# A change to a kernel

A Trainium2 kernel in raw Bass. Each change is traced through the code before it is run; then its result is given, and at the end why.

## The inputs

From the reference program:

~~~python
D_MODEL = 1024
BATCH = 1
SEQ = 1024
DEPTH = 1
GRID_W = 64
CTX_LEN = 256
N_BRANCH = 4
CONF_D = 512
CONF_K = 31
SSD_D = 768
SSD_HEADS = 12
SSD_HEAD_DIM = 64
SSD_GROUPS = 4
SSD_HPG = SSD_HEADS // SSD_GROUPS
SSD_STATE = 128
SSD_CONV_K = 3
SSD_CHUNK = 128
SSD_BC = SSD_GROUPS * SSD_STATE
SSD_XBC = SSD_D + 2 * SSD_BC
SSD_PROJ = SSD_D + SSD_XBC + 2 * SSD_HEADS
HY_D = 512
HY_ORDER = 2
HY_SHORT_K = 3
HY_EMB = 33
HY_BANDS = (HY_EMB - 1) // 2
HY_HID = 64
HY_N_FILT = HY_ORDER * 2 * HY_D
HY_MIN_DECAY = math.log(1e-2) / 1.5
HY_MAX_DECAY = math.log(1e-2) / 0.3
SC_D = 512
SC_K = 3
OFF_A = 0
OFF_B = OFF_A + 2 * CONF_D
OFF_C = OFF_B + SSD_PROJ
OFF_D = OFF_C + 3 * HY_D
OFF_G = OFF_D + 3 * SC_D
PROJ_TOTAL = OFF_G + N_BRANCH * D_MODEL
MOE_GROUPS = 4
MOE_EPG = 8
MOE_EXPERTS = MOE_GROUPS * MOE_EPG
MOE_TOP_K = 2
MOE_FF = 512
MOE_BLOCK = 128
DN_ALPHA = (2 * DEPTH) ** 0.25
DN_BETA = (8 * DEPTH) ** -0.25
LN_EPS = 1e-5
F32 = jnp.float32
~~~

The reference program's inputs, by name, type and shape:

~~~text
x: float32 [1, 1024, 1024]
c: float32 [1, 1024]
ctx: float32 [1, 256, 1024]
c_ctx: float32 [1024]
w_mod: float32 [1, 1024, 6144]
b_mod: float32 [1, 6144]
ln_g: float32 [1, 2, 1024]
ln_b: float32 [1, 2, 1024]
w_in: float32 [1, 1024, 10776]
conf_dw_w: float32 [1, 31, 512]
conf_dw_b: float32 [1, 512]
conf_ln_g: float32 [1, 512]
conf_ln_b: float32 [1, 512]
ssd_conv_w: float32 [1, 3, 1792]
ssd_conv_b: float32 [1, 1792]
ssd_a_log: float32 [1, 2, 12]
ssd_dt_bias: float32 [1, 2, 12]
ssd_d: float32 [1, 12]
ssd_norm_g: float32 [1, 768]
hy_short_w: float32 [1, 3, 1536]
hy_short_b: float32 [1, 1536]
hy_w1: float32 [1, 33, 64]
hy_b1: float32 [1, 64]
hy_w2: float32 [1, 64, 64]
hy_b2: float32 [1, 64]
hy_freq: float32 [1, 2, 64]
hy_w3: float32 [1, 64, 2048]
hy_bias: float32 [1, 2, 512]
sc_conv_w: float32 [1, 3, 512]
w_branch_a: float32 [1, 512, 1024]
w_branch_b: float32 [1, 768, 1024]
w_branch_c: float32 [1, 512, 1024]
w_branch_d: float32 [1, 512, 1024]
w_out: float32 [1, 1024, 1024]
rt_group_w: float32 [1, 1024, 4]
rt_group_b: float32 [1, 4]
rt_expert_w: float32 [1, 1024, 32]
rt_expert_b: float32 [1, 32]
ex_w_gate: float32 [1, 32, 1024, 512]
ex_w_up: float32 [1, 32, 1024, 512]
ex_w_down: float32 [1, 32, 512, 1024]
~~~

## The kernel

This version passes the check below. Parts that the changes do not touch are left out, as marked.

~~~python
import math
from dataclasses import dataclass
from contextlib import ExitStack, contextmanager
import numpy as np
import concourse.bass as bass
from concourse import mybir
F32 = mybir.dt.float32
F32R = mybir.dt.float32r
I32 = mybir.dt.int32
ALU = mybir.AluOpType
ACT = mybir.ActivationFunctionType
AX = mybir.AxisListType
P = 128
D = 1024
T = 1024
KT = D // P
TT = T // P
CTX = 256
GRID_W = 64
# ... lines 20 to 22 left out
HEADS = 12
# ... lines 24 to 29 left out
HY_D = 512
# ... lines 31 to 33 left out
MOE_GROUPS = 4
MOE_EPG = 8
EXPERTS = MOE_GROUPS * MOE_EPG
FF = 512
ALPHA = 2.0 ** 0.25
# ... lines 39 to 41 left out
RING = 4
HALVES = ((0, 512), (512, 1024))
# ... lines 44 to 49 left out
HY_ORDER = 2
# ... lines 51 to 104 left out
ROW_AT, N_ROWS = places(ROWS)
# ... lines 106 to 162 left out
        self.eng, self.sem, self.start, self.steps = eng, sem, 0, 0
# ... lines 164 to 171 left out
        before, steps = self.start, self.steps
# ... lines 173 to 234 left out
class Kernel:
# ... lines 236 to 238 left out
        sb = self.resident(ctx)
        self.uT = sb("uT", [P, KT, T])
        self.uT_rest = twin(nc, "uT", [P, KT, T])
        self.spare = sb("spare", [P, KT, T])
# ... lines 243 to 249 left out
        self.ps = ctx.enter_context(nc.psum_tensor("ps", [P, 8, 512], F32))
    def resident(self, ctx):
        return lambda name, shape, dt=F32: ctx.enter_context(self.nc.sbuf_tensor(f"sb_{name}", shape, dt))
# ... lines 253 to 255 left out
    def const(self, name, i=0, n=None):
        at, end = CONST_AT[name]
        return self.consts[:, at + i:end if n is None else at + i + n]
# ... lines 259 to 262 left out
    def stage(self, name):
        nc, sems = self.nc, []
        with ExitStack() as ctx:
            def sb(n, shape, dt=F32):
                return ctx.enter_context(nc.sbuf_tensor(f"{name}_{n}", shape, dt))
            def sem(n):
                s = nc.alloc_semaphore(f"{name}_{n}")
                sems.append(s)
                return s
            yield sb, sem
            nc.clear_and_free_semaphores(sems)
            nc.all_engine_barrier()
    def split_product(self, slot, upper, x_rest, x_upper, out, cols, kt=KT, ready=None):
        lo, hi = cols
# ... lines 277 to 297 left out
        sb = k.resident(ctx)
# ... lines 299 to 303 left out
    nc, a, ring, ps = k.nc, k.a, k.ring, k.ps
# ... lines 305 to 321 left out
        filt_ready, folded, mags_ready, summed = sem("filt_ready"), sem("folded"), sem("mags_ready"), sem("summed")
# ... lines 323 to 327 left out
            def _(sp):
                sp.dma_start(cc[:, :, :], a["ccT"]).then_inc(cc_in, 16)
                for dst, src in ((featT[:, :], a["featT"]), (w1[:, :], a["hy_w1"]), (k.cols[:, :], a["cols"]),
                                 (w2[:, :], a["hy_w2"])):
                    sp.dma_start(dst, src).then_inc(feat_in, 16)
                sp.dma_start(w3[:, :], a["hy_w3"]).then_inc(w3_in, 16)
                sp.dma_start(k.consts[:, :], a["consts"]).then_inc(consts_in, 16)
                sp.dma_start(deltas[:, :], a["neg_deltas"][0].partition_broadcast(P)).then_inc(deltas_in, 16)
                ring.stream(sp)
# ... lines 337 to 417 left out
            def _(pool):
                nc.gpsimd.memset(mag_sum[:, :, :, :], 0.0).then_inc(summed, 1)
                pool.wait_ge(summed, 1)
                for n, (t, o) in enumerate(halves):
                    pool.wait_ge(mags_ready, n + 1)
                    if n >= 2:
                        pool.wait_ge(summed, n)
                    nc.gpsimd.tensor_tensor(mag_sum[:, o, :, :], mag_sum[:, o, :, :], mags[:, n % 2, :, :],
                                            ALU.add).then_inc(summed, 1)
                pool.wait_ge(summed, len(halves) + 1)
# ... lines 428 to 475 left out
    nc, a, ring, ps = k.nc, k.a, k.ring, k.ps
# ... lines 477 to 480 left out
        bias = sb("bias", [1, HY_ORDER, HY_D])
# ... lines 482 to 503 left out
            def _(sp):
                sp.dma_start(bias[:, :, :].rearrange("p o c -> p (o c)"),
                             a["rows"][:, ROW_AT["hy_bias"][0]:ROW_AT["hy_bias"][1]]).then_inc(bias_in, 16)
                sp.dma_start(k.uT[:, :, :], a["xT"].rearrange("(k p) t -> p k t", p=P)).then_inc(x_in, 16)
                ring.stream(sp)
                store(sp, len(units) - 1, last_stored)
                for b in range(2):
                    sp.wait_ge(stored[b], 2 * 16 * len(range(b, len(units) - 1, 2)))
                sp.wait_ge(last_stored, 2 * 16)
# ... lines 513 to 548 left out
            def _(act):
                for n in range(len(units)):
                    sums_done(act, n)
                    if n >= 2:
                        act.wait_ge(sums_read, n - 1)
                    nc.scalar.copy(second[:, n % 2, :], ps[:, 4 * (n % 2) + 1, :]).then_inc(second_ready, 1)
                    for kt in split_at(n):
                        act.wait_ge(x_in, 16)
                        nc.scalar.activation(k.uT[:, kt, :], k.uT[:, kt, :], ACT.Identity, bias=k.mod[:, kt, 0:1],
                                             scale=k.mod[:, 8 + kt, 0:1]).then_inc(modulated, 1)
                        act.wait_ge(modulated, kt + 1)
                        nc.scalar.copy(k.uT_upper[:, kt, :], k.uT[:, kt, :]).then_inc(u_cast, 1)
# ... lines 561 to 588 left out
            def _(pool):
                for n in range(len(units) - 1):
                    store(pool, n, stored[n % 2])
# ... lines 592 to 607 left out
    for name, (lo, hi) in COL_AT.items():
# ... lines 609 to 612 left out
    rows = np.concatenate([ssd_dt_bias[0].ravel(), ssd_a_log[0].ravel(), ssd_d[0], hy_bias[0].ravel(),
                           rt_group_b[0], rt_expert_b[0], ln_g[0, 0], ln_b[0, 0], ln_g[0, 1], ln_b[0, 1],
                           b_mod[0, 2 * D:]])[None, :]
# ... lines 616 to 662 left out
    nc, a, ring, ps = k.nc, k.a, k.ring, k.ps
# ... lines 664 to 674 left out
        def banks(m):
            return 2 * (m % 2)
        with nc.Block() as block:
            @block.sync
            def _(sp):
                ring.stream(sp)
# ... lines 681 to 736 left out
            def _(v):
                ch = Chain(v, dve)
                ch.step(nc.vector.memset(line, 0.0))
                for m in range(2):
                    split_weights(k, None, v, base, m, upper, cast, w_split)
                for m in range(n):
                    src, dst = line[:, m % 2, :], conv[:, m % 2, :]
                    tap = [k.col("hy_short_w", m * 3 + i) for i in range(3)]
                    v.wait_ge(lined, m + 1)
                    if m >= 2:
                        v.wait_ge(shaped_ready, m - 1)
                    ch.step(nc.vector.tensor_scalar(dst, src[:, 0:T], tap[0], None, ALU.mult))
                    ch.wait()
                    ch.step(nc.vector.scalar_tensor_tensor(out=dst, in0=src[:, 1:T + 1], scalar=tap[1], in1=dst,
                                                           op0=ALU.mult, op1=ALU.add))
                    ch.wait()
                    nc.vector.scalar_tensor_tensor(out=dst, in0=src[:, 2:T + 2], scalar=tap[2], in1=dst,
                                                   op0=ALU.mult, op1=ALU.add).then_inc(convolved, 1)
                    if m + 2 < n:
                        split_weights(k, None, v, base, m + 2, upper, cast, w_split)
def ssd_scan_stages(k, merged):
    with ExitStack() as ctx:
        sb = k.resident(ctx)
# ... lines 760 to 765 left out
    nc, a, ring, ps = k.nc, k.a, k.ring, k.ps
# ... lines 767 to 786 left out
        bias, a_log = sb("bias", [P, H2]), sb("a_log", [P, H2])
# ... lines 788 to 802 left out
        def banks(m):
            return 3 * (m % 2)
# ... lines 805 to 831 left out
            def _(sp):
                sp.dma_start(uc[:, :, :], a["ctxT"].rearrange("(k p) t -> p k t", p=P)).then_inc(uc_in, 16)
                sp.dma_start(bias[:, :], k.row("dt_bias")).then_inc(small_in, 16)
                sp.dma_start(a_log[:, :], k.row("a_log")).then_inc(small_in, 16)
                ring.stream(sp)
                for m in range(items - 2, items):
                    store_z(sp, m, last_out)
                sp.wait_ge(rows_out, 32)
                for b in range(2):
                    sp.wait_ge(chan_out[b], 16 * sum(q % 2 == b for q in range(7, convs + 1)))
                    sp.wait_ge(tok_out[b], 16 * len(turn_order[:-2][b::2]))
                sp.wait_ge(last_out, 32)
# ... lines 844 to 1048 left out
                        ch.step(nc.vector.tensor_copy(heads(dt["total"]), tmp[:, :, :]))
                ch.wait()
            @block.gpsimd
            def _(pool):
                for m in range(1, items - 2):
                    if 6 < m <= convs:
                        pool.wait_ge(shaped_ready, m)
                        pool.dma_start(a["xbc_chan"][m - 7], shaped[:, m % 2, 0:T]).then_inc(chan_out[m % 2], 16)
                    if m == turning + 3:
                        pool.wait_ge(cum_split, 2)
                        for piece, src in enumerate((cum_up, cum_lo)):
                            pool.dma_start(a["cum_rows"][piece].rearrange("f r t -> r f t"),
                                           src[:, :, :].bitcast(F32)).then_inc(rows_out, 16)
                    if with_ctx(m):
                        t = turn_no(m)
                        pool.wait_ge(turned_ready, reads_until(m) + 3)
                        pool.dma_start(a["xbc_tok"][:, :, (m - 1) * P:m * P].rearrange("c p m -> p c m"),
                                       turned[:, t % 2, :, :]).then_inc(tok_out[t % 2], 16)
                    elif convs < m < items - 2:
                        store_z(pool, m, tok_out[turn_no(m) % 2])
def stage_scan(k, dt, merged):
    nc, a, ps = k.nc, k.a, k.ps
# ... lines 1071 to 1076 left out
        rows = sb("rows", [P, 2, HEADS * P], F32R)
# ... lines 1078 to 1094 left out
        grown, summed, mixed, off_read, state_done, y_begun, y_done, dve = (sem(x) for x in (
            "grown", "summed", "mixed", "off_read", "state_done", "y_begun", "y_done", "dve"))
# ... lines 1097 to 1102 left out
        def at(name, c, d, lo=0, hi=HEADS):
# ... lines 1104 to 1210 left out
                    nc.tensor.matmul(ps[:, 3 + q, 0:half], k.const("ident"), skip[:, q * half:(q + 1) * half],
                                     start=True, stop=False)
# ... lines 1213 to 1254 left out
            def _(act):
                nc.scalar.copy(eye[:, :], k.const("ident")).then_inc(rounded, 1)
                nc.scalar.copy(ones[:, :], k.ones[:, :]).then_inc(rounded, 1)
                def grow(n, u):
                    act.wait_ge(seg_mm, 6 * n + u + 1)
                    if n >= 2:
                        act.wait_ge(diag_mm, 2 * (n - 2) + u // 3 + 1)
                    if n >= 1:
                        act.wait_ge(summed, 2 * (n - 1) + u // 3 + 1)
                    for d in range(2):
                        for e in range(2):
                            h = 2 * u + e
                            dst = grow_b[:, h, :] if d else grow_f[:, n % 2, h, :]
                            at_col = d * PAIR + e * P
                            ins = nc.scalar.activation(dst, ps[:, SEG[(6 * n + u) % 3], at_col:at_col + P], ACT.Exp,
                                                       bias=at("bias", chunk(n), d, h, h + 1))
                    ins.then_inc(grown, 1)
                for n in range(CHUNKS):
                    for u in range(6):
                        grow(n, u)
# ... lines 1275 to 1352 left out
def merge_part(k, name, sem, upper, y_upper, gates, prod, yT, yT_rest, kt, merged, norm=None, late=None, kept=0):
    nc, ring, ps, a = k.nc, k.ring, k.ps, k.a
# ... lines 1355 to 1360 left out
    if norm is not None:
        y_tok, z_tok, y_out, z, gated, ss = norm
        z_in, gate_done, squared, mean_ready, root, normed, turned, out_ready = (sem(f"{name}_{x}") for x in (
# ... lines 1364 to 1383 left out
    def pool_program(pool):
# ... lines 1385 to 1392 left out
        if late is not None:
            pool.wait_ge(late_zero, 1)
            lo, hi = ROW_AT["b_late"]
# ... lines 1396 to 1449 left out
    def scalar_program(act, taken):
# ... lines 1451 to 1457 left out
        for i in range(KT):
            if norm is not None:
                act.wait_ge(gate_done, i + 1)
                nc.scalar.activation(y_tok[:, i, 0:SSD_D], gated[:, i % 2, :], ACT.Square,
                                     accum_out=ss[:, i:i + 1]).then_inc(squared, 1)
# ... lines 1463 to 1489 left out
    def vector_program(v, y_done, ahead):
# ... lines 1491 to 1506 left out
        def merge(i):
# ... lines 1508 to 1512 left out
            mine = merged[:, i, :]
# ... lines 1514 to 1589 left out
            def _(sp):
                for _ in range(len(parts) + 1):
                    k.ring.stream(sp)
            @block.gpsimd
            def _(pool):
                for part in parts:
                    part.pool(pool)
            @block.tensor
            def _(pe):
                part_c.tensor(pe, lambda pe, q: None)
                part_b.tensor(pe, part_c.free)
                part_cs.tensor(pe, part_b.free)
                part_a.tensor(pe, part_cs.free)
                part_d.tensor(pe, part_a.free)
            @block.scalar
            def _(act):
                part_c.scalar(act, lambda act: None)
                part_b.scalar(act, part_c.taken)
                part_cs.scalar(act)
                part_a.scalar(act, part_cs.taken)
                part_d.scalar(act, part_a.taken)
            @block.vector
            def _(v):
                part_c.first(v)
                part_c.vector(v, None, part_b.first)
                part_b.vector(v, part_c.done, part_cs.first)
                part_cs.vector(v, part_a.first)
                part_a.vector(v, part_cs.done, part_d.first)
                part_d.vector(v, lambda v: None, None)
# ... lines 1619 to 1625 left out
def stage_long_conv(k, q_tok, q_rest, y_cT, work, work_rest):
    nc, a, ring, ps = k.nc, k.a, k.ring, k.ps
# ... lines 1628 to 1633 left out
    with k.stage("lc") as (sb, sem):
# ... lines 1635 to 1656 left out
        with nc.Block() as block:
            @block.sync
            def _(sp):
                ring.stream(sp)
            @block.gpsimd
            def _(pool):
                def keep(n):
                    lo, hi = HALVES[n % 2]
                    pool.wait_ge(gate_read, n + 1)
                    pool.dma_start(a["gates_c"][n // 2, :, lo:hi], staged[:, :]).then_inc(gate_out, 16)
                for u in range(UNITS):
                    if u >= 2:
                        pool.wait_ge(spec_free, u - 1)
                    pool.dma_start(spec[:, u % 2, :, :, :], a["spectra"][u]).then_inc(spec_in[u % 2], 16)
                    if u >= 2:
                        keep(u - 2)
                for n in range(UNITS - 2, UNITS):
                    keep(n)
                pool.wait_ge(gate_out, 16 * 2 * KEPT)
            @block.tensor
            def _(pe):
# ... lines 1678 to 1714 left out
                def gate_half(g, h):
# ... lines 1716 to 1722 left out
                    lo, hi = HALVES[h]
# ... lines 1724 to 1858 left out
def conformer_part(k, sem, upper, y_aT, y_dT, room):
    nc, ring, ps = k.nc, k.ring, k.ps
    tiles = CONF_D // P
    rows = T // GRID_W
# ... lines 1863 to 1869 left out
    conf_ready, added, sum_mm, centred = sem("conf_ready"), sem("added"), sem("sum_mm"), sem("centred")
    squared, squares_added, squares_mm = sem("squared"), sem("squares_added"), sem("squares_mm")
    var_ready, root, scaled, silu_done = sem("var_ready"), sem("root"), sem("scaled"), sem("silu_done")
    cg_ready, xv_read, bg_read = sem("cg_ready"), sem("xv_read"), sem("bg_read")
    total, rstd = sig[:, 0, :], sig[:, 1, :]
    squares = val
    def banks(b):
        return ps[:, b:b + 2, :].rearrange("p b n -> p (b n)")
# ... lines 1878 to 1912 left out
    def scalar_program(act):
# ... lines 1914 to 1941 left out
        for t in range(tiles):
            act.wait_ge(scaled, t + 1)
            nc.scalar.activation(y_aT[:, t, :], y_aT[:, t, :], ACT.Silu, bias=k.col("conf_ln_b", t),
                                 scale=k.col("conf_ln_g", t)).then_inc(silu_done, 1)
# ... lines 1946 to 1951 left out
    def vector_program(v, ahead):
        ch = Chain(v, dve)
        tt = nc.vector.tensor_tensor
# ... lines 1955 to 1958 left out
        def taps(t, first, end):
            acc = y_aT[:, t, :]
            for n in range(first, end):
# ... lines 1962 to 1969 left out
                lo, hi = max(0, -s) * GRID_W, (rows - max(0, s)) * GRID_W
# ... lines 1971 to 1986 left out
        def short_conv(i):
# ... lines 1988 to 1991 left out
            weights = [k.col("sc_conv_w", 3 * i + n) for n in range(3)]
# ... lines 1993 to 2041 left out
        for t in range(tiles):
            tt(y_aT[:, t, :], y_aT[:, t, :], total, ALU.subtract).then_inc(centred, 1)
# ... lines 2044 to 2054 left out
        nc.vector.tensor_scalar(rstd, banks(6), 1.0 / CONF_D, EPS, ALU.mult, ALU.add).then_inc(var_ready, 1)
        v.wait_ge(root, 1)
# ... lines 2057 to 2059 left out
        for t in range(tiles):
            tt(y_aT[:, t, :], y_aT[:, t, :], rstd, ALU.mult).then_inc(scaled, 1)
# ... lines 2062 to 2064 left out
    def free_program(pe, q):
        sem, count = ((cg_ready, tiles), (xv_read, tiles), (bg_read, tiles), (var_ready, 1))[q]
# ... lines 2067 to 2073 left out
class LayerNorm:
    def __init__(self, k, sb, sem, g_row, b_row):
        self.k, self.g, self.b = k, g_row, b_row
        self.stats, self.mv = sb("ln_stats", [P, 2, 6]), sb("ln_mv", [P, 2])
        self.var, self.root = sem("ln_var"), sem("ln_root")
    def scalar(self, act, n):
        act.wait_ge(self.var, n + 1)
        self.k.nc.scalar.activation(self.mv[:, 1:2], self.mv[:, 1:2], ACT.Sqrt).then_inc(self.root, 1)
    def vector(self, v, ch, s, n, out, last_sem):
        nc = self.k.nc
        stt = nc.vector.scalar_tensor_tensor
        for h, (lo, hi) in enumerate(HALVES):
# ... lines 2086 to 2090 left out
        ch.step(stt(out=s, in0=s, scalar=self.mv[:, 0:1], in1=self.g, op0=ALU.subtract, op1=ALU.mult))
        v.wait_ge(self.root, n + 1)
        ch.step(nc.vector.reciprocal(self.mv[:, 1:2], self.mv[:, 1:2]))
        ch.wait()
        stt(out=out, in0=s, scalar=self.mv[:, 1:2], in1=self.b, op0=ALU.mult, op1=ALU.add).then_inc(last_sem, 1)
def placed(nc, name, shape, dtype, offset):
    return nc.alloc_sbuf_tensor_at(name, shape, dtype, offset=offset)
# ... lines 2098 to 2109 left out
def tail_stages(k, merged, merged_rest, rows):
    with ExitStack() as ctx:
# ... lines 2112 to 2121 stand in the diff
    HALF = KT * FF // 2
    QF = FF // 2
    CH, SLOT_N, AHEAD = 6, 4, 16
    with k.stage("ex") as (sb, sem):
        u_raw = sb("u_raw", [P, 2, KT * FF])
        u_rest = twin(nc, "ex_u_raw", [P, 2, KT * FF])
        w_out = u_raw[:, :, :].rearrange("p b (k n) -> p (b k) n", n=D)
        w_lo = u_rest[:, :, :].rearrange("p b (k n) -> p (b k) n", n=D)
# ... lines 2130 to 2132 left out
        ln_at = nc.sbuf_base - 4 * 2 * D
        ln_g, ln_b = ln_rows[:, 0, :], ln_rows[:, 1, :]
        xh = sb("xh", [P, 4, D])
        xh_at = nc.sbuf_base - 4 * 4 * D
        x_res, h1 = xh[:, 0:2, :], xh[:, 2:4, :]
        su = sb("su", [P, 2, D])
        su_at = nc.sbuf_base - 4 * 2 * D
        s, u_chan = su[:, 0, :], su[:, 1, :].rearrange("p (k n) -> p k n", n=P)
        logits = sb("logits", [P, TT, 36])
        ln = LayerNorm(k, sb, sem, ln_g, ln_b)
        more = placed(nc, "ex_upper", [P, 2, HALF], F32R, xh_at)
        in_block = placed(nc, "ex_in_block", [P, 2 * TT, P], F32R, su_at)
        of_block = sb("of_block", [P, 2 * TT, SLOTS], F32R)
        hid_up = placed(nc, "ex_hid_up", [P, FF // P, P], F32R, ln_at)
        hid_lo = placed(nc, "ex_hid_lo", [P, FF // P, P], F32R, ln_at + 4 * FF)
        act_g = placed(nc, "ex_act_g", [P, FF], F32, ln_at + 8 * FF)
        hid = placed(nc, "ex_hid", [P, FF], F32, ln_at + 12 * FF)
        ids_f, gather_f = sb("ids_f", [P, SLOTS]), sb("gather_f", [P, SLOTS])
# ... lines 2151 to 2156 stand in the diff
            "group": [TT], "g_exp": [TT, G], "g_prob": [TT], "best": [2, TT], "which": [TT], "every": [E],
            "count": [E], "extra": [E], "scan": [2, E], "shift": [E], "dest": [2, TT], "at_f": [2, 2 * TT],
            "owner": [EXTRA, E], "owner_e": [EXTRA],
        })
        own, miss, cand, hot, chosen, before, place = (rt[n] for n in (
            "own", "miss", "cand", "hot", "chosen", "before", "place"))
        top, miss_g, cand_g, group, g_exp, g_prob = (rt[n] for n in (
            "top", "miss_g", "cand_g", "group", "g_exp", "g_prob"))
        best, which, every, count, extra, scan, shift = (rt[n] for n in (
# ... lines 2166 to 2181 left out
        mix_read, x_used, h_ready, h_out = sem("mix_read"), sem("x_used"), sem("h_ready"), [sem("h_out0"), sem("h_out1")]
        u_ready, u_turned, u_chan_ready, logit_mm, logit_ready = (sem(n) for n in (
            "u_ready", "u_turned", "u_chan_ready", "logit_mm", "logit_ready"))
        u_out = sem("u_out")
        g_exp_in, g_exp_ready, d_ready, d_exp_ready, rank_in, rank_mm = (sem(n) for n in (
            "g_exp_in", "g_exp_ready", "d_ready", "d_exp_ready", "rank_in", "rank_mm"))
# ... lines 2188 to 2190 left out
        cast, whole, used = sem("cast"), sem("whole"), sem("used")
        x_mm, x_cast, x_ready = sem("x_mm"), sem("x_cast"), sem("x_ready")
# ... lines 2193 to 2198 stand in the diff
            return upper[(CH * b + m) % SLOT_N]
        def fixed_blocks(eng, body):
            for b in range(2):
                body(b, b, 0)
            with eng.Fori(1, EXPERTS // 2) as j:
                for b in range(2):
                    body(j * 2 + b, b, j)
# ... lines 2206 to 2208 left out
        def extra_blocks(eng, body):
            n = extra_count(eng)
            with eng.Fori(0, EXTRA // 2) as j:
                for b in range(2):
                    with eng.If(j * 2 + b < n):
                        body(j * 2 + (EXPERTS + b), b, j + EXPERTS // 2)
            return n
        with nc.Block() as block:
            @block.sync
            def _(sp):
# ... lines 2219 to 2232 left out
                def load_block(i, b, e):
                    for m, name in enumerate(("ex_g", "ex_u", "ex_d")):
                        sp.wait_ge(used, i * CH + (AHEAD - 2 * CH + 2 * m + 2))
                        sp.dma_start(raw[m][:, b, :], item(a[name], e)).then_inc(w_in[m][b], 16)
                sp.wait_ge(u_turned, TT)
                sp.wait_ge(u_out, 16 * TT)
                sp.dma_start(k.uT[:, 5, :], k.row("ln_g2")).then_inc(early_in, 16)
                sp.dma_start(k.uT[:, 6, :], k.row("ln_b2")).then_inc(early_in, 16)
                with sp.Fori(1, EXPERTS // 2) as j:
                    for b in range(2):
                        load_block(j * 2 + b, b, j * 2 + b)
                def extra(i, b, j):
# ... lines 2245 to 2250 stand in the diff
                    pool.wait_ge(h_ready, t + 1)
                    pool.dma_start(a["h1"][t], h1[:, t % 2, :]).then_inc(h_out[t % 2], 16)
                    pool.wait_ge(u_ready, t + 1)
                    pool.dma_start(a["u_tok"][t * P:(t + 1) * P, :], u[:, t, :]).then_inc(u_out, 16)
                for b in range(2):
                    pool.wait_ge(h_out[b], 16 * TT // 2)
                pool.wait_ge(u_out, 16 * TT)
# ... lines 2258 to 2272 left out
                for i in range(EXPERTS):
                    gather(i + 2)
                    scatter(i)
                pool.wait_ge(y_out, 16 * EXPERTS)
                n = extra_count(pool)
                for q in range(EXTRA - 1):
                    with pool.If(n > q):
                        if q + 2 < EXTRA:
# ... lines 2281 to 2286 stand in the diff
                    for h, (lo, hi) in enumerate(HALVES):
                        mm = nc.tensor.matmul(ps[:, 2 * part + h, :], k.ones[:, :], rows[:, part, lo:hi],
# ... lines 2289 to 2291 left out
                def project(t):
                    if t >= 2:
                        pe.wait_ge(mix_read, t - 1)
# ... lines 2295 to 2334 left out
                nc.tensor.matmul(ps[:, 0, 0:TT * E], k.const("before"), chosen.rearrange(rows_of),
                                 start=False, stop=True)
# ... lines 2337 to 2342 left out
                pe.sem_inc(x_mm, 1)
                pe.sem_inc(used, AHEAD)
# ... lines 2345 to 2361 left out
                def body(i, b, j):
                    pe.wait_ge(x_ready, i + 1)
                    for h in range(2):
                        pe.wait_ge(whole, i * CH + (h + 1))
# ... lines 2366 to 2369 left out
                        mm.then_inc(used, 1)
                    for h, bank in enumerate((1, 7)):
                        pe.wait_ge(whole, i * CH + (2 + h + 1))
# ... lines 2373 to 2376 left out
                        mm.then_inc(used, 1)
# ... lines 2378 to 2384 left out
                    for h in range(2):
                        pe.wait_ge(whole, i * CH + (4 + h + 1))
                        pe.wait_ge(hidc_ready, i * 2 + (h + 1))
                        for q in range(2):
                            f = 2 * h + q
                            for n in range(2):
                                cols = slice(q * D + n * 512, q * D + (n + 1) * 512)
                                mm = three(ps[:, 5 + n, :], hid_up[:, f, :], hid_lo[:, f, :], slot(4 + h, b)[:, cols],
                                           chunk(rest, 4 + h, b)[:, cols], f == 0, f == FF // P - 1)
# ... lines 2394 to 2399 stand in the diff
                    act.wait_ge(rows_mm, part + 1)
                    nc.scalar.activation(rows[:, part, :], ps[:, 2 * part:2 * part + 2, :].rearrange("p b n -> p (b n)"),
                                         ACT.Identity, bias=1.0 if part == 2 else 0.0).then_inc(rows_ready, 1)
# ... lines 2403 to 2405 left out
                def cast_merged(t):
                    if t >= RING:
                        act.wait_ge(mix_mm, t - RING + 1)
                    nc.scalar.copy(m_up[:, t % RING, :, :], merged[:, :, t * P:(t + 1) * P]).then_inc(m_cast, 1)
# ... lines 2410 to 2430 left out
                def cast_chunk(i, b, j, m):
                    act.wait_ge(w_in[m // 2][b], j * 16 + 16)
                    act.wait_ge(used, i * CH + (m + AHEAD - SLOT_N + 1))
# ... lines 2434 to 2442 left out
                nc.scalar.activation(which, which, ACT.Exp).then_inc(d_exp_ready, 1)
                nc.scalar.preload_act_table(ACT.Silu)
                for b in range(2):
# ... lines 2446 to 2451 stand in the diff
                        act.wait_ge(y_out, i * 16 - 16)
                    nc.scalar.copy(y, ps[:, 5:7, :].rearrange("p b n -> p (b n)")).then_inc(y_ready, 1)
                def body(i, b, j):
# ... lines 2455 to 2457 left out
                    if first:
                        act.sem_inc(y_ready, 1)
# ... lines 2460 to 2464 left out
                    act.wait_ge(used, i * CH + (AHEAD + 2))
                    nc.scalar.activation(act_g[:, :], ps[:, 0, :], ACT.Silu).then_inc(g_ready, 1)
                    cast_chunk(i, b, j, 5)
                    for h, bank in enumerate((0, 4)):
                        act.wait_ge(hid_mm, i * 2 + (h + 1))
                        nc.scalar.copy(hid_up[:, 2 * h:2 * h + 2, :], ps[:, bank, 0:QF].rearrange("p (f n) -> p f n", n=P)
                                       ).then_inc(hid_cast, 1)
# ... lines 2472 to 2477 stand in the diff
                def rest_w_out(kt):
# ... lines 2479 to 2481 left out
                def rest_merged(t):
                    v.wait_ge(m_cast, t + 1)
                    cols = slice(t * P, (t + 1) * P)
                    nc.vector.tensor_tensor(merged_rest[:, :, cols], merged[:, :, cols], m_up[:, t % RING, :, :].bitcast(F32),
# ... lines 2486 to 2493 left out
                def rest_chunk(i, b, m):
                    v.wait_ge(cast, i * CH + (m + 1))
# ... lines 2496 to 2500 left out
                for t in range(TT):
# ... lines 2502 to 2505 left out
                    nc.vector.tensor_tensor(s, ps[:, 2 * b:2 * b + 2, :].rearrange("p b n -> p (b n)"),
                                            rows[:, 0, :], ALU.mult).then_inc(mix_read, 1)
                    v.wait_ge(mix_read, t + 1)
# ... lines 2509 to 2518 left out
                    nc.vector.tensor_tensor(u[:, t, :], s, rows[:, 1, :], ALU.add).then_inc(u_ready, 1)
# ... lines 2520 to 2526 left out
                def do(ins):
                    ch.step(ins)
                    ch.wait()
# ... lines 2530 to 2533 left out
                tt, ts, stt = nc.vector.tensor_tensor, nc.vector.tensor_scalar, nc.vector.scalar_tensor_tensor
# ... lines 2535 to 2538 left out
                tt(cand_g, g, wide(top, G), ALU.subtract).then_inc(g_exp_in, 1)
# ... lines 2540 to 2567 left out
                tt(which, best[:, 1, :], best[:, 0, :], ALU.subtract).then_inc(d_ready, 1)
# ... lines 2569 to 2591 left out
                ch.step(ts(place_i[:, 1, :], place_i[:, 0, :], 7, None, ALU.logical_shift_right))
                ch.wait()
                do(ts(place_i[:, 0, :], place_i[:, 0, :], P - 1, None, ALU.bitwise_and))
# ... lines 2595 to 2598 left out
                    return iota[:, 0:width].unsqueeze(1).broadcast_to([P, 2 * TT, width])
                do(tt(of_block[:, :, :], index(SLOTS), hot_at(at_f[:, 1, :], SLOTS), ALU.is_equal))
# ... lines 2601 to 2606 stand in the diff
                do(ts(gather_f[:, :], ps[:, 7, 0:SLOTS], float(T), -float(T), ALU.is_gt, ALU.mult))
                do(tt(gather_f[:, :], gather_f[:, :], ids_f[:, :], ALU.add))
# ... lines 2609 to 2611 left out
                      iota[0:1, 0:EXTRA].unsqueeze(2).broadcast_to([1, EXTRA, E]), ALU.is_le))
                do(reduce(owner_e[0:1, :], owner[0:1, :, :], AX.X, ALU.add))
# ... lines 2614 to 2624 stand in the diff
                    cols = slice(h * QF, (h + 1) * QF)
                    nc.vector.tensor_tensor(hid[:, cols], act_g[:, cols], ps[:, bank, 0:QF], ALU.mult).then_inc(hid_ready, 1)
                for m in range(2):
                    rest_chunk(0, 0, m)
                def body(i, b, j):
# ... lines 2630 to 2637 left out
                    for h, bank in enumerate((0, 4)):
                        v.wait_ge(hid_cast, i * 2 + (h + 1))
                        part = slice(2 * h, 2 * h + 2)
                        nc.vector.tensor_tensor(hid_lo[:, part, :], ps[:, bank, 0:QF].rearrange("p (f n) -> p f n", n=P),
# ... lines 2642 to 2729 stand in the diff
                    if t + 1 < TT:
                        if t:
                            v.wait_ge(ready, t)
                        residual(t + 1)
                    variance(t)
                    normalise(t)
                v.wait_ge(ready, TT)
# ... lines 2737 to 2764 left out
def build_program(nc, a):
# ... lines 2766 to 2768 left out
    with ExitStack() as ctx:
        k = Kernel(nc, a, ctx)
        k.ring.plan([(n, source, name not in ("conv", "merge_c")) for name, n, source in weight_segments(a)])
        filter_stages(k)
        merged = k.resident(ctx)("merged", [P, KT, T])
        merged_rest = twin(nc, "merged", [P, KT, T])
        with ExitStack() as branches:
# ... lines 2776 to 2779 left out
            rows = stage_mixers(k, y_cT, y_cT_rest, merged)
# ... lines 2781 to 2794 left out
~~~

## The check

Each version is built for the chip and then run in the instruction-level simulator with its race detector on. The run must end, and the outputs must be finite and agree with the reference within bounds. A version can fail by a data race, a semaphore race, a deadlock, NaN or inf, wrong values, a read of memory that it has not written, or a refusal by the build. The simulator fills memory that was never written with NaN and refuses most reads of bytes that still belong to an earlier tile. The race detector takes semaphore waits and drains, with what follows from them, as order. Queue order serves between TensorE's matmuls and transposes, except in the row-tile case below; on another engine it does not order a compute instruction's write after an earlier compute instruction's read, whatever the distance. It also counts as data races, when nothing orders them, two engines on one PSUM bank and 32-partition quadrant, reads included; two matmuls from different row tiles of one tiling mode into one bank and quadrant; and two Pool instructions in which different Q7 cores both read or both write the same 16 partitions, the cores being counted from each operand's start partition. A wait on an engine's compute instruction covers its earlier compute instructions. Most reads of SBUF or PSUM bytes last written under another tensor's name are refused, padding included.

## Change 1, to the kernel above

~~~diff
--- before.py
+++ after.py
@@ -2112,10 +2112,8 @@
         sb = k.resident(ctx)
         weights = sb("weights", [P, 2, TT])
         plan = sb("plan", [1, EXTRA + 1], I32)
-        early_in = ctx.enter_context(k.nc.semaphore("early_in"))
-        stage_experts(k, rows, weights, plan, merged, merged_rest, early_in)
-        stage_combine(k, rows, weights, merged, early_in)
-def stage_experts(k, rows, weights, plan, merged, merged_rest, early_in):
+        stage_experts(k, rows, weights, plan, merged, merged_rest)
+def stage_experts(k, rows, weights, plan, merged, merged_rest):
     nc, a, ps = k.nc, k.a, k.ps
     u = k.uT
     E, G = EXPERTS, MOE_GROUPS
@@ -2151,6 +2149,8 @@
         none = sb("none", [P, SLOTS])
         gather_at, scatter_at = sb("gather_at", [P, SLOTS], I32), sb("scatter_at", [P, SLOTS], I32)
         place_i = sb("place_i", [P, 2, 2 * TT], I32)
+        diag_1 = sb("diag_1", [P, TT, P])
+        diag = (k.uT[:, 7, :].rearrange("p (t n) -> p t n", n=P), diag_1[:, :, :])
         rt = carve(rows[:, 0:3, :].rearrange("p r d -> p (r d)"), {
             "own": [TT, E], "miss": [TT, E], "cand": [TT, E], "hot": [2, TT, E], "chosen": [TT, E],
             "before": [TT, E], "place": [TT, E], "top": [TT], "miss_g": [TT, G], "cand_g": [TT, G],
@@ -2193,6 +2193,22 @@
         g_ready, hid_ready = sem("g_ready"), sem("hid_ready")
         hid_mm, hid_cast, hidc_ready = sem("hid_mm"), sem("hid_cast"), sem("hidc_ready")
         y_ready, y_out = sem("y_ready"), sem("y_out")
+        mine = (u_raw[:, :, :].rearrange("p b (k n) -> p (b k) n", n=D), k.spare)
+        h1_back, ln2_g, ln2_b = merged[:, :, :], k.uT[:, 5, :], k.uT[:, 6, :]
+        acc2 = placed(nc, "ex_acc", [P, 2, D], F32, su_at)
+        res = placed(nc, "ex_res", [P, RING, D], F32, xh_at)
+        centred = placed(nc, "ex_centred", [P, D], F32, ln_at + 8 * FF)
+        totals = sb("totals", [P, 3, TT])
+        total, spread, rstd = (totals[:, n, :] for n in range(3))
+        early_in, weights_ready, blocks_done, rows_done = (sem(n) for n in (
+            "early_in", "weights_ready", "blocks_done", "rows_done"))
+        row_in, back_in = [sem(f"row_in{t}") for t in range(TT)], [sem(f"back_in{t}") for t in range(TT)]
+        out = [sem(f"out{n}") for n in range(RING)]
+        diag_set, mixed, mixed_read, summed, act_own, spread_in, var_ready, root, inverse, scaled, ready = (
+            sem(n) for n in ("diag_set", "mixed", "mixed_read", "summed", "act_own", "spread_in", "var_ready", "root",
+                             "inverse", "scaled", "ready"))
+        def banks(t):
+            return ps[:, 2 * (t % 4):2 * (t % 4) + 2, :].rearrange("p b n -> p (b n)")
         def chunk(parts, m, b):
             return parts[m // 2][:, b, (m % 2) * HALF:(m % 2 + 1) * HALF]
         def slot(m, b):
@@ -2245,6 +2261,23 @@
                     e = sp.value_load(plan[0:1, bass.ds(i - EXPERTS, 1)], min_val=0, max_val=EXPERTS - 1)
                     load_block(i, b, e)
                 extra_blocks(sp, extra)
+                def load_back(t):
+                    sp.dma_start(h1_back[:, t, :], a["h1"][t]).then_inc(back_in[t], 16)
+                sp.wait_ge(blocks_done, 1)
+                for t in range(TT // 2):
+                    load_back(t)
+                sp.wait_ge(rows_done, 1)
+                for t in range(TT):
+                    for r in range(2):
+                        sp.dma_start(mine[r][:, t, :], a["y_rows"][r * T + t * P:r * T + (t + 1) * P, :]
+                                     ).then_inc(row_in[t], 16)
+                    if t < TT // 2:
+                        load_back(t + TT // 2)
+                for t in range(TT):
+                    sp.wait_ge(ready, t + 1)
+                    sp.dma_start(a["out"][t * P:(t + 1) * P, :], res[:, t % RING, :]).then_inc(out[t % RING], 16)
+                for n in range(RING):
+                    sp.wait_ge(out[n], 16 * TT // RING)
             @block.gpsimd
             def _(pool):
                 for t in range(TT):
@@ -2281,6 +2314,7 @@
                             gather(EXPERTS + q + 2)
                         scatter(EXPERTS + q)
                         pool.wait_ge(y_out, 16 * (EXPERTS + q + 1))
+                pool.sem_inc(rows_done, 1)
             @block.tensor
             def _(pe):
                 for part in range(LATE):
@@ -2394,6 +2428,18 @@
                         mm.then_inc(used, 1)
                 fixed_blocks(pe, body)
                 extra_blocks(pe, body)
+                pe.wait_ge(used, AHEAD + CH * EXPERTS)
+                pe.sem_inc(blocks_done, 1)
+                pe.wait_ge(diag_set, 2 * TT)
+                for t in range(TT):
+                    if t >= 4:
+                        pe.wait_ge(mixed_read, t - 3)
+                    pe.wait_ge(row_in[t], 32)
+                    for r in range(2):
+                        for h, (lo, hi) in enumerate(HALVES):
+                            mm = nc.tensor.matmul(ps[:, 2 * (t % 4) + h, :], diag[r][:, t, :], mine[r][:, t, lo:hi],
+                                                  start=(r == 0), stop=(r == 1))
+                    mm.then_inc(mixed, 1)
             @block.scalar
             def _(act):
                 def mod_row(part):
@@ -2446,6 +2492,12 @@
                     act.wait_ge(h_out[b], 16 * TT // 2)
                 cast_first(2)
                 cast_first(3)
+                act.wait_ge(u_out, 16 * TT)
+                act.wait_ge(weights_ready, 2)
+                for t in range(TT):
+                    for r in range(2):
+                        nc.scalar.activation(diag[r][:, t, :], k.const("ident"), ACT.Copy,
+                                             scale=weights[:, r, t:t + 1]).then_inc(diag_set, 1)
                 def y_take(i):
                     act.wait_ge(used, i * CH + AHEAD)
                     if not isinstance(i, int):
@@ -2472,6 +2524,17 @@
                 fixed_blocks(act, body)
                 n = extra_blocks(act, body)
                 y_take(n + EXPERTS)
+                nc.scalar.preload_act_table(ACT.Sqrt)
+                for t in range(TT):
+                    acc = acc2[:, t % 2, :]
+                    act.wait_ge(summed, t + 1)
+                    nc.scalar.activation(centred[:, :], acc, ACT.Copy, scale=-1.0 / D,
+                                         accum_out=total[:, t:t + 1]).then_inc(act_own, 1)
+                    act.wait_ge(act_own, t + 1)
+                    nc.scalar.activation(centred[:, :], acc, ACT.Square, bias=total[:, t:t + 1],
+                                         accum_out=spread[:, t:t + 1]).then_inc(spread_in, 1)
+                    act.wait_ge(var_ready, t + 1)
+                    nc.scalar.activation(rstd[:, t:t + 1], spread[:, t:t + 1], ACT.Sqrt).then_inc(root, 1)
             @block.vector
             def _(v):
                 ch = Chain(v, dve)
@@ -2601,6 +2664,12 @@
                 tt(of_block[:, :, :], of_block[:, :, :].bitcast(F32), hot_at(k.const("assign"), SLOTS),
                    ALU.mult).then_inc(hot_ready, 1)
                 tt(in_block[:, :, :], index(P), hot_at(at_f[:, 0, :], P), ALU.is_equal).then_inc(hot_ready, 1)
+                v.wait_ge(d_exp_ready, 1)
+                do(ts(top, which, 1.0, None, ALU.add))
+                do(nc.vector.reciprocal(top, top))
+                tt(weights[:, 0, :], top, g_prob, ALU.mult).then_inc(weights_ready, 1)
+                v.wait_ge(weights_ready, 1)
+                tt(weights[:, 1, :], weights[:, 0, :], which, ALU.mult).then_inc(weights_ready, 1)
                 v.wait_ge(ids_mm, 1)
                 do(ts(none[:, :], ps[:, 7, 0:SLOTS], 0.0, float(8 * T), ALU.is_equal, ALU.mult))
                 do(stt(out=ids_f[:, :], in0=ps[:, 7, 0:SLOTS], scalar=1.0, in1=none[:, :], op0=ALU.subtract, op1=ALU.add))
@@ -2614,11 +2683,6 @@
                 do(ts(owner_e[0:1, :], owner_e[0:1, :], float(E - 1), None, ALU.min))
                 do(nc.vector.tensor_copy(plan[:, 0:EXTRA], owner_e[0:1, :]))
                 nc.vector.tensor_copy(plan[:, EXTRA:EXTRA + 1], ends[0:1, E - 1:E]).then_inc(plan_ready, 1)
-                v.wait_ge(d_exp_ready, 1)
-                do(ts(top, which, 1.0, None, ALU.add))
-                do(nc.vector.reciprocal(top, top))
-                do(tt(weights[:, 0, :], top, g_prob, ALU.mult))
-                do(tt(weights[:, 1, :], weights[:, 0, :], which, ALU.mult))
                 def multiply(i, h, bank):
                     v.wait_ge(g_ready, i + 1)
                     v.wait_ge(used, i * CH + (AHEAD + 3 + h))
@@ -2642,88 +2706,29 @@
                                                 hid_up[:, part, :].bitcast(F32), ALU.subtract).then_inc(hidc_ready, 1)
                 fixed_blocks(v, body)
                 extra_blocks(v, body)
-def stage_combine(k, rows, weights, merged, early_in):
-    nc, a, ps = k.nc, k.a, k.ps
-    with k.stage("cb") as (sb, sem):
-        y, h1 = (sb("y0", [P, TT, D]), k.spare), merged[:, :, :]
-        ln_g, ln_b = k.uT[:, 5, :], k.uT[:, 6, :]
-        diag = sb("diag", [P, 2, TT, P])
-        s, res = sb("s", [P, 2, D]), sb("res", [P, RING, D])
-        centred = sb("centred", [P, D])
-        total, spread, rstd = sb("total", [P, TT]), sb("spread", [P, TT]), sb("rstd", [P, TT])
-        y_in, h_in = [sem(f"y_in{t}") for t in range(TT)], [sem(f"h_in{t}") for t in range(TT)]
-        out = [sem(f"out{n}") for n in range(RING)]
-        diag_set, mixed, mix_read, summed, act_own, spread_in, var_ready, root, inverse, scaled, ready = (sem(n) for n in (
-            "diag_set", "mixed", "mix_read", "summed", "act_own", "spread_in", "var_ready", "root", "inverse", "scaled",
-            "ready"))
-        def banks(t):
-            return ps[:, 2 * (t % 4):2 * (t % 4) + 2, :].rearrange("p b n -> p (b n)")
-        with nc.Block() as block:
-            @block.sync
-            def _(sp):
-                for t in range(TT):
-                    for r in range(2):
-                        sp.dma_start(y[r][:, t, :], a["y_rows"][r * T + t * P:r * T + (t + 1) * P, :]).then_inc(y_in[t], 16)
-                    sp.dma_start(h1[:, t, :], a["h1"][t]).then_inc(h_in[t], 16)
-                for t in range(TT):
-                    sp.wait_ge(ready, t + 1)
-                    sp.dma_start(a["out"][t * P:(t + 1) * P, :], res[:, t % RING, :]).then_inc(out[t % RING], 16)
-                for n in range(RING):
-                    sp.wait_ge(out[n], 16 * TT // RING)
-            @block.tensor
-            def _(pe):
-                for t in range(TT):
-                    pe.wait_ge(diag_set, 2 * (t + 1))
-                    if t >= 4:
-                        pe.wait_ge(mix_read, t - 3)
-                    pe.wait_ge(y_in[t], 32)
-                    for r in range(2):
-                        for h, (lo, hi) in enumerate(HALVES):
-                            mm = nc.tensor.matmul(ps[:, 2 * (t % 4) + h, :], diag[:, r, t, :], y[r][:, t, lo:hi],
-                                                  start=(r == 0), stop=(r == 1))
-                    mm.then_inc(mixed, 1)
-            @block.scalar
-            def _(act):
-                for t in range(TT):
-                    for r in range(2):
-                        nc.scalar.activation(diag[:, r, t, :], k.const("ident"), ACT.Copy,
-                                             scale=weights[:, r, t:t + 1]).then_inc(diag_set, 1)
-                for t in range(TT):
-                    acc = s[:, t % 2, :]
-                    act.wait_ge(summed, t + 1)
-                    nc.scalar.activation(centred[:, :], acc, ACT.Copy, scale=-1.0 / D,
-                                         accum_out=total[:, t:t + 1]).then_inc(act_own, 1)
-                    act.wait_ge(act_own, t + 1)
-                    nc.scalar.activation(centred[:, :], acc, ACT.Square, bias=total[:, t:t + 1],
-                                         accum_out=spread[:, t:t + 1]).then_inc(spread_in, 1)
-                    act.wait_ge(var_ready, t + 1)
-                    nc.scalar.activation(rstd[:, t:t + 1], spread[:, t:t + 1], ACT.Sqrt).then_inc(root, 1)
-            @block.vector
-            def _(v):
-                stt = nc.vector.scalar_tensor_tensor
                 def residual(t):
-                    acc = s[:, t % 2, :]
+                    acc = acc2[:, t % 2, :]
                     v.wait_ge(mixed, t + 1)
-                    nc.vector.tensor_tensor(acc, banks(t), rows[:, 3, :], ALU.mult).then_inc(mix_read, 1)
-                    v.wait_ge(mix_read, t + 1)
-                    v.wait_ge(h_in[t], 16)
-                    stt(out=acc, in0=h1[:, t, :], scalar=ALPHA, in1=acc, op0=ALU.mult, op1=ALU.add).then_inc(summed, 1)
+                    nc.vector.tensor_tensor(acc, banks(t), rows[:, 3, :], ALU.mult).then_inc(mixed_read, 1)
+                    v.wait_ge(mixed_read, t + 1)
+                    v.wait_ge(back_in[t], 16)
+                    stt(out=acc, in0=h1_back[:, t, :], scalar=ALPHA, in1=acc, op0=ALU.mult, op1=ALU.add).then_inc(summed, 1)
                 def variance(t):
                     v.wait_ge(spread_in, t + 1)
                     nc.vector.tensor_scalar(spread[:, t:t + 1], spread[:, t:t + 1], 1.0 / D, EPS, ALU.mult,
                                             ALU.add).then_inc(var_ready, 1)
                 def normalise(t):
-                    acc = s[:, t % 2, :]
+                    acc = acc2[:, t % 2, :]
                     if t == 0:
                         v.wait_ge(early_in, 32)
-                    stt(out=acc, in0=acc, scalar=total[:, t:t + 1], in1=ln_g, op0=ALU.add, op1=ALU.mult).then_inc(scaled, 1)
+                    stt(out=acc, in0=acc, scalar=total[:, t:t + 1], in1=ln2_g, op0=ALU.add, op1=ALU.mult).then_inc(scaled, 1)
                     v.wait_ge(root, t + 1)
                     nc.vector.reciprocal(rstd[:, t:t + 1], rstd[:, t:t + 1]).then_inc(inverse, 1)
                     v.wait_ge(scaled, t + 1)
                     v.wait_ge(inverse, t + 1)
                     if t >= RING:
                         v.wait_ge(out[t % RING], 16 * (t // RING))
-                    stt(out=res[:, t % RING, :], in0=acc, scalar=rstd[:, t:t + 1], in1=ln_b,
+                    stt(out=res[:, t % RING, :], in0=acc, scalar=rstd[:, t:t + 1], in1=ln2_b,
                         op0=ALU.mult, op1=ALU.add).then_inc(ready, 1)
                 residual(0)
                 for t in range(TT):
~~~

### Trace

1. Hunks in order.
   - `early_in` moves into the stage and `stage_combine` is dropped.
   - `diag_1` (4096 B) is added, and `diag[0]` takes `k.uT[:, 7, :]`.
   - Views and tensors are added: `mine`, `h1_back`, `acc2`, `res`, `centred`, `totals`, plus 35 semaphores and `banks`.
   - SP gains `load_back`, the row loads and the output stores.
   - Pool gains `sem_inc(rows_done)`.
   - PE gains `blocks_done` and the combine matmuls on banks 0-7.
   - ACT gains the 16 diag writes and, later, the sums and roots.
   - DVE computes `weights` before the `ids_mm` wait, and the residual and normalise loops follow its blocks.

2. Placed sizes.
   - `ex_acc` is 2*1024*4 = 8192 B at `su_at`, the size of `su`.
   - `ex_res` is 4*1024*4 = 16384 B at `xh_at`, the size of `xh`.
   - `ex_centred` starts at 8*FF = 4096 and is 4096 B long, ending at 8192, the end of the LN rows. It covers exactly `act_g` and `hid`.
   - Each is written under its own name before it is read: `acc2` by `residual`, `centred` by ACT, `res` by `normalise`. No foreign-name read arises.
   - New resident bytes are 4096 + 96. Several allocations are left out, so the SBUF total cannot be formed.

3. Does moving `weights` break a dependency?
   - `top` was last read by `tt(cand_g, g, wide(top, G), ...).then_inc(g_exp_in, 1)`. `g_exp_in` and `g_exp_ready` name a round trip through ACT, whose waits are in left-out lines. Later steps of the vector program, ending in `d_ready` and `v.wait_ge(d_exp_ready, 1)`, lie between as well.
   - `which` is exponentiated by ACT with `d_exp_ready`, and that is waited.
   - The first product increments `weights_ready` to 1, DVE waits for 1, and the second product makes it 2. ACT waits for 2.
   - None of the printed later lines (`ids_f`, `gather_f`, `owner`) reads `top`.

4. Can ACT and DVE block each other here?
   - ACT waits `u_out` 128 and `weights_ready` 2 before its first `body`.
   - DVE reaches the weights after `hot_ready` and needs only `d_exp_ready`, which ACT issued before `preload_act_table(ACT.Silu)`.
   - Pool issues all eight `u_out` DMAs in its first loop. No cycle shows.

5. `diag[0]` overwrites u tile 7.
   - Its DMA reader is covered by `act.wait_ge(u_out, 16 * TT)`.
   - The PE turns of u feed the logits, which feed `which` and then `weights_ready`, so they are earlier.
   - LN rows land in `uT` 5 and 6, not 7.
   - Whether a gather or y tile uses `uT` 7 stands in left-out lines and cannot be decided.
   - `diag` is read only under `uT` and `diag_1`, the names it is written under. PE waits `diag_set` 16 = 2*8.

6. PSUM: combine t=0 writes banks 0,1, t=1 banks 2,3, t=2 banks 4,5, t=3 banks 6,7.
   - The last DVE work of a body is the subtract with `hidc_ready`, and PE waits for it before the out product. Earlier DVE reads of any bank are covered.
   - The last ACT read is `y_take(n + EXPERTS)` on banks 5,6. It gives `y_ready`, then scatter, `y_out`, `rows_done`, the row DMAs and `row_in[t]` 32, which PE waits for.
   - At t=4 PE waits `mixed_read` 1, and at t=7 it waits 4. Each matches the bank pair's previous reader, and `start=(r == 0)` opens each group afresh.

7. Overwriting `u_raw` and `spare`: SP waits `rows_done`.
   - Pool waits `y_out` at `16 * EXPERTS` and, for extras, `16 * (EXPERTS + q + 1)` before the increment.
   - The last y copy waited for `used` at i*CH+AHEAD with i = n+32, so every block's PE reads are complete, extras included.
   - The DRAM rows are complete by the same chain.

8. Is the early `h1` load equally safe?
   - `pe.wait_ge(used, AHEAD + CH * EXPERTS)` asks for 16+192 = 208, the end of the fixed blocks.
   - With n=0 extras this covers every PE read. ACT casts and DVE rests fed those matmuls.
   - With n>0 the value 208 was reached before the extra matmuls, so the wait does not cover them. The PSUM page of the Trainium skill says a sequencer-only increment may fire while a matmul is in flight.
   - SP then writes `h1_back[:, 0:4, :]`, the first half of `merged`.

9. When would that collide?
   - The mapping of `raw` and `rest` is left out. If `merged` holds the down weights, half b is `merged[:, 4b:4b+4, :]`.
   - n even: the last block has b=1 and reads tiles 4-7. Its out matmuls follow `hidc_ready`, which depends on its own earlier PE work and hence on the completed b=0 block. Tiles 0-3 are free, and tiles 4-7 load only after `rows_done`.
   - n odd: the last block reads tiles 0-3, and nothing orders those reads before the load. That is a race, conditional on the routing.
   - 2048 choices over 32 experts average 64 for blocks of 128, so extras need an expert above twice the mean. The printed lines do not give n.

10. DRAM `h1`: ACT waits `h_out[b]` 64 for both b before `cast_first(2)`. Those casts feed PE blocks, then `blocks_done`, then SP's read. Ordered.

11. Statistics loop.
    - ACT at t=0 waits `summed` 1, writes `centred` and `total`, waits `act_own` 1, then squares. Its next write of `centred` follows the `var_ready` wait, which follows `spread_in`.
    - DVE `residual(2)` rewrites `acc2[:,0]` after `ready` 1. The output of `normalise(0)` is then complete, and `spread_in` 1 shows ACT's reads done.
    - `res` slot 0 at t=4 waits `out[0]` 16. SP finally waits 32 = 16*8/4 on each. `early_in` reaches 32 from two DMAs.
    - First write of `res` over `ex_upper`: it follows `mixed`, which follows `row_in` and therefore every block.

12. ACT tables and operands: Copy with a [P,1] scale is a legal form. The Trainium skill lists copy as filler in every set, so it runs between the Silu preload and Silu. `preload_act_table(ACT.Sqrt)` precedes Sqrt, and DVE uses one PSUM tensor input in `residual`. The combine matmuls read plain F32 on both sides, at 512 columns per bank.

13. Weighing. Buffers, banks and counts close for the fixed blocks. The only weak order is `blocks_done` with an odd number of extra blocks; it depends on data and is not certain. The undecided items are space and the use of `uT` tile 7. The riskiest new access is SP's load into `merged[:, 0:4, :]`, closed by the `used` wait of 208 when no extra block runs, and by `hidc_ready` when n is even. The forecast is a pass, with a data race as the main alternative.

Verdict before the run: it passes the check (chance of passing: 68 in 100).

### Result

The version failed with a data race.

~~~text
RaceCondition: Single-core race (core 0)
WRITE(sb_merged) without proper synchronization with prior op READ(merged_rest_1080) which is PE instruction #10881, but this WRITE is only synchronized with PE instructions through #10878. The current op is SDMA packets on HWDGE queue of SP (qSPDynamicHW) engines 0,1,2,3,4,5,6,7,8,9,10,11,12,13,14,15 (#372 on engine 0).
Prior Instruction I-14046 :  PE Matmult out=[dt.float32@ps_set+2560:[[4096, 128], [1, 512]]] in=[dt.float32r@merged_rest_1080_set:[[8192, 128], [1, 512]], dt.float32r@ex_hid_up_12007_set:[[512, 128], [1, 128]]] start_tensor_calc=False stop_tensor_calc=False tile_size=(128, 128) tile_position=(0, 0) 
Current Instruction I-12197 :  SP DMACopy wait:S[ex_blocks_done]>=1 out=[dt.float32@sb_merged_set:[[8192, 128], [1, 1024]]] in=[dt.float32@h1_set:[[1024, 128], [1, 1024]]] queue=qSPDynamicHW mode=Copy oob_is_err=True cce_op=AluOpType.bypass single_packet=False ant_dge_precooked=True  update:S[ex_back_in0]+=16
~~~

## Trying a fix

Step 9 found this, with step 8: the wait for 208 counts no extra block. The message's PE #10881 writes bank 5 (2560 = 5 * 512) from `merged_rest` without offset, likely an odd final extra block's b=0 half; `load_back(0)`, released by `ex_blocks_done`, is ordered only through #10878.

~~~diff
--- before.py
+++ after.py
@@ -2428,6 +2428,6 @@
                         mm.then_inc(used, 1)
                 fixed_blocks(pe, body)
-                extra_blocks(pe, body)
-                pe.wait_ge(used, AHEAD + CH * EXPERTS)
+                n = extra_blocks(pe, body)
+                pe.wait_ge(used, (n + EXPERTS) * CH + AHEAD)
                 pe.sem_inc(blocks_done, 1)
                 pe.wait_ge(diag_set, 2 * TT)
~~~

Each executed block adds six to `used`, so the new count is reached only when the last extra block's matmuls have finished; `blocks_done` then orders all of them before the load. ACT's `y_take(n + EXPERTS)` already waits on the same expression. The loads the extra blocks need are issued before SP waits, so no cycle arises. The risk is the lifetime of `n` on PE, or a later fault in the merged combine. Chance of passing: 86 in 100.

The patched version passed the check.

The pass confirms that counting the extra blocks orders the load after their reads; the patched version was not run on a chip. It cures the fault. It gives up starting the first four `h1` loads while matmuls of the last extra block may still be in flight, which for an even n above 0 is, by step 9's argument, a little more order than needed. SP could instead wait on `used` with its own n, or issue these loads after `rows_done`, which would drop the early load.

## Why change 1 failed

By the PSUM page of the Trainium skill, a sequencer-only increment such as `pe.sem_inc(blocks_done, 1)` waits only for earlier instructions to be dispatched, so by itself it proves no completion; an increment on the matmul, such as `mm.then_inc(used, 1)`, does when the wait counts it. Before the change, `stage_combine` loaded h1 after the barrier that closes `k.stage`. A chip would be exposed too: the DMA can replace weights that queued matmuls still read.

The trace in hindsight. Steps 8 and 9 had the cause and the failing parity. The error is step 9's discount, "average 64 for blocks of 128", carried into step 13 as "not certain" and "The forecast is a pass".

A mean load of 64 does not bound one expert's load, and no printed line makes n zero or even. The code spends `EXTRA` slots, `plan` and `extra_count` on overflow, and two other waits count it: Pool waits `16 * (EXPERTS + q + 1)` and ACT ends with `y_take(n + EXPERTS)`. Step 9's argument for an even n holds by the printed waits and its assumed mapping of the left-out `raw` and `rest`, but was not run on its own.

To carry over. When a "work finished" signal is placed after a loop with a runtime trip count, check that its wait target includes that count, or that another wait or an explicit drain orders the runtime part; a constant target by itself covers only the fixed part, and a sequencer increment adds no completion of its own. Do not discount such a gap by a guess about average input data.
